# A change to a kernel

A Trainium2 kernel in Tile. Each change is traced through the code before it is run; then its result is given, and at the end why.

## The inputs

From the reference program:

~~~python
D_MODEL = 1024
BATCH = 1
SEQ = 512
DEPTH = 2
N_MIXERS = 2
N_HEADS = 16
HEAD_DIM = D_MODEL // N_HEADS
Q_BLOCK = 128
SSM_GROUP = 16
N_GROUPS = D_MODEL // SSM_GROUP
STATE = 64
D_FF = ((8 * D_MODEL // 3 + 127) // 128) * 128
CONV_W = 3
N_ATTN = (DEPTH + 1) // 2
N_SSM = DEPTH // 2
EPS = 1e-6
DT_MIN = 1e-3
DT_MAX = 1e-1
kernel_name = "hybrid_stickbreak_s5_convffn_adaln"
_drawn_inputs = setup_inputs
def setup_inputs(seed: int = 0) -> dict:
    key = jax.random.key(seed)
    ks = iter(jax.random.split(key, 40))
    nrm = lambda shape, std: jax.random.normal(next(ks), shape, jnp.float32) * std
    D, G, P, H, F = D_MODEL, N_GROUPS, STATE, SSM_GROUP, D_FF
    n_idx = jnp.arange(P, dtype=jnp.float32)
    inp = {}
    inp["x"] = nrm((BATCH, SEQ, D), 1.0)
    inp["c"] = nrm((BATCH, D), 1.0)
    inp["norm_mix"] = 1.0 + nrm((DEPTH, D), 0.02)
    inp["norm_ffn"] = 1.0 + nrm((DEPTH, D), 0.02)
    inp["w_mod"] = nrm((DEPTH, D, 6 * D), 0.5 * D ** -0.5)
    inp["b_mod"] = nrm((DEPTH, 6 * D), 0.02)
    inp["w_qkv"] = nrm((N_ATTN, D, 3 * D), D ** -0.5)
    inp["w_o_attn"] = nrm((N_ATTN, D, D), D ** -0.5)
    inp["w_in_ssm"] = nrm((N_SSM, D, D), D ** -0.5)
    inp["a_re"] = -0.5 + nrm((N_SSM, G, P), 0.01)
    inp["a_im"] = math.pi * n_idx + nrm((N_SSM, G, P), 0.01)
    inp["log_dt"] = jax.random.uniform(next(ks), (N_SSM, G), jnp.float32,
                                       math.log(DT_MIN), math.log(DT_MAX))
    inp["b_re"] = nrm((N_SSM, G, P, H), (2 * H) ** -0.5)
    inp["b_im"] = nrm((N_SSM, G, P, H), (2 * H) ** -0.5)
    inp["c_re"] = nrm((N_SSM, G, H, P), (2 * P) ** -0.5 * 4.0)
    inp["c_im"] = nrm((N_SSM, G, H, P), (2 * P) ** -0.5 * 4.0)
    inp["d_skip"] = nrm((N_SSM, D), 1.0)
    inp["w_glu"] = nrm((N_SSM, D, D), D ** -0.5)
    inp["b_glu"] = nrm((N_SSM, D), 0.02)
    inp["w_o_ssm"] = nrm((N_SSM, D, D), D ** -0.5)
    inp["w_up"] = nrm((DEPTH, D, 2 * F), D ** -0.5)
    inp["conv_w"] = nrm((DEPTH, CONV_W, 2 * F), CONV_W ** -0.5)
    inp["conv_b"] = nrm((DEPTH, 2 * F), 0.02)
    inp["w_down"] = nrm((DEPTH, F, D), F ** -0.5)
    inp["norm_out"] = 1.0 + nrm((D,), 0.02)
    inp["w_fin"] = nrm((D, 2 * D), 0.5 * D ** -0.5)
    inp["b_fin"] = nrm((2 * D,), 0.02)
    return inp
def setup_inputs(seed=0):
    import zlib
    import numpy as np
    out = dict(_drawn_inputs(seed))
    spreads = {}
    factors = {'norm_mix': 8.0,
     'norm_ffn': 7.087,
     'a_re': 64.0,
     'b_im': 2.688,
     'c_im': 2.677,
     'b_glu': 64.0,
     'conv_b': 7.45,
     'norm_out': 8.333,
     'b_re': 2.978,
     'c_re': 2.949,
     'b_fin': 2.902}
    for name, (base, spread) in spreads.items():
        noise = np.random.default_rng([zlib.crc32(name.encode()), seed]).standard_normal(out[name].shape)
        drawn = base * np.exp(spread * noise) if base else spread * noise
        out[name] = __import__('jax').numpy.asarray(drawn.astype(out[name].dtype))
    for name, factor in factors.items():
        out[name] = (out[name] * factor).astype(out[name].dtype)
    return out
~~~

## The kernel

This version passes the check below. Parts that the changes do not touch are left out, as marked.

~~~python
import math
from contextlib import ExitStack, contextmanager
import concourse.bass as bass
import concourse.tile as tile
from concourse import mybir
F32 = mybir.dt.float32
F32R = mybir.dt.float32r
BF16 = mybir.dt.bfloat16
I32 = mybir.dt.int32
AF = mybir.ActivationFunctionType
ALU = mybir.AluOpType
PSUM = bass.MemoryType.PSUM
DRAM = bass.MemoryType.DRAM
P = 128
T = 512
D = 1024
KD = D // P
F = 2816
NF = F // P
NH = 16
HD = 64
NG = 64
NPAIR = NG // 2
GROUPS = (8, 8, 6)
CH = 8
NC = T // CH
EPS = 1e-6
# ... lines 28 to 40 stand in the diff
APIN = 7
FILL = (4, 7, 10, 14)
FILL0 = (8, 10, 12, 14)
FILL7 = (6, 9, 12, 15)
TST = (0, 2, 3)
FINK = 5
FINV = 1
FINA = 8
FINS = 8
FINT = 1
FINL = 1
FORD = (0, 1, 2, 3, 4, 5, 6, 7)
# ... lines 53 to 59 stand in the diff
TAIL = 3
# ... lines 61 to 67 stand in the diff
_COLS = [("c0", KD), ("norm_mix", 2 * KD), ("norm_ffn", 2 * KD), ("b_mod", 96), ("norm_out", KD),
         ("b_fin", 16), ("b_glu", KD), ("conv_w", 2 * 3 * 2 * NF), ("conv_b", 2 * 2 * NF),
         ("d_skip", KD), ("log_dt", NPAIR), ("a_re", NPAIR), ("a_im", NPAIR)]
_OFF = {}
_n = 0
for _k, _w in _COLS:
    _OFF[_k] = _n
# ... lines 75 to 81 left out
def _trunk(ctx, tc, I, out, tap):
    nc = tc.nc
    V, S, G, PE, SP = nc.vector, nc.scalar, nc.gpsimd, nc.tensor, nc.sync
# ... lines 85 to 91 left out
    mm = pool("mm", 6, space=PSUM)
    aux = pool("aux", 2, space=PSUM)
    dram = pool("dram", space=DRAM)
    def bank(p=None, name="ps"):
        p = p or mm
        return p.tile([P, 512], F32, tag="b", name=name)
# ... lines 98 to 104 left out
    SP.dma_start(crow, I["c"])
    for k in range(KD):
        SP.dma_start(x[k], I["xT"][k * P:(k + 1) * P, :])
# ... lines 108 to 118 left out
    pin = {"head": []}
    line = {}
    def follow(eng, fn):
        with tc.issue_after(line[eng].ins) if eng in line else ExitStack():
            line[eng] = fn()
        return line[eng]
    def load_w(src, n=D, name="w", own=None, lined=False):
        raw = wp.tile([P, D], F32, tag="wraw", bufs=3, name=name + "_r")
        if own:
            wh, wl = (own.tile([P, D], F32R, tag=name + g, name=name + g) for g in ("_h", "_l"))
        else:
            wh = wp.tile([P, D], F32R, tag="wH", bufs=NW, name=name + "_h")
            wl = wp.tile([P, D], F32R, tag="wL", bufs=NW, name=name + "_l")
        pin["load"] = SP.dma_start(raw[:, :n], src)
        order = follow if lined else lambda eng, fn: fn()
        order("S", lambda: S.activation(wh[:, :n], raw[:, :n], AF.Copy))
        pin["split"] = order("V", lambda: V.tensor_tensor(wl[:, :n], raw[:, :n], wh[:, :n].bitcast(F32), ALU.subtract))
        return wh, wl
    def mm3(ps, lhs, rhs, start, stop, pinned=False):
        (ah, al), (bh, bl) = lhs, rhs
        ins = PE.matmul(ps, ah, bh, start=start, stop=False)
        if pinned:
            tc.keep_in_program_order(ins)
        PE.matmul(ps, ah, bl, start=False, stop=False)
        PE.matmul(ps, al, bh, start=False, stop=stop)
    def head_w(srcs, nm):
        hx = ExitStack()
        own = hx.enter_context(tc.tile_pool(name=f"hw{nm}", bufs=1, side="right", reuse_waits="tile"))
        return hx, [load_w(src, name=f"{nm}{q}", own=own if q < 2 else None) for q, src in enumerate(srcs)]
    def wk(w, k):
        return w[0][:, k * P:(k + 1) * P], w[1][:, k * P:(k + 1) * P]
    raw = cp.tile([P, 112], F32, tag="modraw", name="modraw")
    mod = cp.tile([P, 112], F32, tag="mod", name="mod")
    G.memset(raw, 0.0)
    def gemv_step(col, pinned=True, w=None, load=True, lined=False):
        if w is None:
            w = gvp.tile([P, D], F32, tag="wg", bufs=2, name=f"wg{col}")
        if load:
            SP.dma_start(w, I["w_modT"][col * P:(col + 1) * P, :])
        mul = lambda: V.scalar_tensor_tensor(w, w, 1.0, cact, ALU.mult, ALU.mult, accum_out=raw[:, col:col + 1])
        ins = follow("V", mul) if lined else mul()
# ... lines 160 to 164 left out
    def mcol(l, v, j):
        return l * 48 + v * 8 + j
    bgq = []
    for l, v in [(0, 2), (0, 3), (0, 4), (0, 5)] + [(1, v) for v in range(6)] + [(2, 0), (2, 1)]:
        for j in range(KD):
            bgq.append((mcol(l, v, j), None))
        bgq.append((None, mcol(l, v, 0)))
    def bg(n, pinned=True, lined=False):
        while n > 0 and bgq:
            c, f = bgq.pop(0)
            if c is None:
                gemv_fin(f)
            else:
                gemv_step(c, pinned, lined=lined)
                n -= 1
        if bgq and bgq[0][0] is None:
            gemv_fin(bgq.pop(0)[1])
# ... lines 182 to 185 left out
    HALF = (slice(0, T // 2), slice(T // 2, T))
    FULL = slice(0, T)
    def new_acc():
        return np_.tile([P, T], F32, tag="acc", bufs=1, name="acc")
    def acc_sq(acc, k, cr=FULL):
        if k == 0:
            S.activation(acc[:, cr], x[0][:, cr], AF.Square)
        else:
            sq = np_.tile([P, T], F32, tag="sq", bufs=2, name="sq")
            S.activation(sq[:, cr], x[k][:, cr], AF.Square)
            V.tensor_tensor(acc[:, cr], acc[:, cr], sq[:, cr], ALU.add)
    def rstd_new(acc):
        return dict(acc=acc, ps=bank(aux, "stat"), dg=np_.tile([P, T], F32, tag="dg", bufs=1, name="dg"), bc={})
# ... lines 199 to 203 left out
    def rstd_y(R, cr, pinned=False, more=(), between=lambda: None):
        t0, t1 = cr.start // P, cr.stop // P
        ps = R["ps"]
        parts = [R["acc"]] + list(more)
        for q, part in enumerate(parts):
            if q:
                between()
            for i in range(t0, t1):
                ins = PE.matmul(ps[:, i:i + 1], part[:, i * P:(i + 1) * P], ones[:, 0:1], start=q == 0 and (i == t0 or len(parts) == 1), stop=q == len(parts) - 1 and (i == t1 - 1 or q == 0))
# ... lines 213 to 220 left out
        V.scalar_tensor_tensor(y, t, 1.5, y, ALU.add, ALU.mult)
        return y
    def rstd_stat(R, cr, pinned=False):
        t0, t1 = cr.start // P, cr.stop // P
        dg = R["dg"]
        y = rstd_y(R, cr, pinned)
        for i in range(t0, t1):
# ... lines 228 to 234 stand in the diff
        R["bc"][cr.start] = bc
    def new_h():
        hh = [hp_.tile([P, T], F32R, tag=f"hH{k}", name=f"hH{k}") for k in range(KD)]
        hl = [hp_.tile([P, T], F32R, tag=f"hL{k}", name=f"hL{k}") for k in range(KD)]
        return hh, hl
    def half_cols(ap, cr):
        return ap.rearrange("p (j c) -> p j c", j=CH)[:, :, cr.start // CH:cr.stop // CH]
    def norm_tile(h, k, bc, a, b, cr=FULL, pinned=False, first=None, mid=None):
# ... lines 243 to 249 stand in the diff
        keep(pin["nt"])
        if first:
            first()
        act = S.activation(hh, t, AF.Identity, bias=b[:, k:k + 1], scale=a[:, k:k + 1])
        keep(act)
        aff = S.activation(u, t, AF.Identity, bias=b[:, k:k + 1], scale=a[:, k:k + 1])
        keep(aff)
        if mid:
            mid()
        dve = V.tensor_tensor(hl, u, hf, ALU.subtract)
        keep(dve)
# ... lines 261 to 275 stand in the diff
            for ins in pin["head"][-1] if pins is None else pins:
                st.enter_context(tc.issue_after(ins.ins))
            yield
    def resid(mt, ps, gate, cr, acc2, perm, lined=False):
        xs, pv = x[mt][:, cr], ps[:, cr]
        if perm:
            xs = xs.rearrange("p (c j) -> p j c", j=CH)
            pv = half_cols(ps, cr)
        add = lambda: V.scalar_tensor_tensor(xs, pv, gate, xs, ALU.mult, ALU.add)
        follow("V", add) if lined else add()
        if acc2 is not None:
            acc_sq(acc2, mt, cr)
    def out_proj(wsrc, rhs, gcol, acc2, nm, tail=TAIL, perm=False, n=D, after=lambda: None, part=(), last=None, head=None, getw=None, step=lambda: None):
        nk = len(rhs)
        whole = KD - (tail if acc2 is not None else 0)
        lined = getw is not None
        getw = getw or (lambda mt: load_w(wsrc(mt), n=n, name=f"{nm}{mt}"))
        def cols(ap, cr):
            return half_cols(ap, cr) if perm and cr != FULL else ap[:, cr]
        def run(ps, w, cr, mid={}, k0=0, pinned=False):
            for k in range(k0, nk):
                if k in mid:
                    mid[k]()
                mm3(cols(ps, cr), wk(w, k), (cols(rhs[k][0], cr), cols(rhs[k][1], cr)), k == 0, k == nk - 1, k in mid or pinned)
        def gate(mt):
            return mod[:, gcol + mt:gcol + mt + 1]
        part = list(part)
        if not part:
            for mt in range(NHOLD):
                w, ps = getw(mt), bank(name=f"{nm}{mt}")
                for k in range(nk - 1):
                    mm3(ps, wk(w, k), rhs[k], k == 0, False, True)
                part.append((w, ps, nk - 1))
        for mt in range(whole):
            if mt < len(part):
                w, ps, k0 = part[mt]
            else:
                w, ps, k0 = getw(mt), bank(name=f"{nm}{mt}"), 0
            run(ps, w, FULL, k0=k0, pinned=mt < len(part))
            step()
            resid(mt, ps, gate(mt), FULL, acc2, perm, lined)
            after()
        ws = [(mt, getw(mt), bank(name=f"{nm}{mt}")) for mt in range(whole, KD)]
        if acc2 is None:
            return None
        if head:
            pin["hw"] = head_w(*head)
        sqrt_table()
        R = rstd_new(acc2)
        ca, cb = HALF
        for mt, w, ps in ws:
            run(ps, w, ca, pinned=True)
            resid(mt, ps, gate(mt), ca, acc2, perm)
        for q, (mt, w, ps) in enumerate(ws):
# ... lines 330 to 332 left out
            if q == 2:
                mid[MIDK if nk > 6 else MIDN] = lambda: rstd_bc(R, ca, aux, True)
            run(ps, w, cb, mid, pinned=True)
# ... lines 336 to 338 left out
            else:
                resid(mt, ps, gate(mt), cb, acc2, perm)
        return R
    def up_src(l, i, s):
        r = (l * 2 * NF + 2 * i + s) * P
        return I["w_up"][r:r + P, :]
    def ffn(l, R, prep=None, last=None, hook=lambda: None):
        b = mod[:, mcol(l, 3, 0):mcol(l, 3, 0) + KD]
        a = scale_of("norm_ffn", l, mcol(l, 4, 0))
        h = new_h()
# ... lines 349 to 356 stand in the diff
                todo += [(up_src(l, i, s), D, f"up{l}_{i}_{s}") for i in range(max(i0, 2), i0 + gn) for s in range(2)]
                todo += [(I["w_down"][(l * KD + mt) * P:(l * KD + mt + 1) * P, i0 * P:(i0 + gn) * P], gn * P, f"dn{l}_{gi}_{mt}") for mt in range(KD)]
                i0 += gn
            made = []
            def split_next(lined=True):
                if todo:
                    src, n, nm = todo.pop(0)
                    made.append(load_w(src, n=n, name=nm, lined=lined))
            def take():
                if not made:
                    split_next(False)
                return made.pop(0)
            def conv(i, s, ps):
# ... lines 370 to 374 left out
                follow("S", lambda: S.activation(ca, ps, AF.Identity, bias=small[:, cb:cb + 1], scale=tapw[2]))
                for q in (1, 2):
                    follow("V", lambda: V.scalar_tensor_tensor(ca[:, q:], ps[:, :T - q], tapw[2 - q], ca[:, q:], ALU.mult, ALU.add))
                return ca
            def unit_out(i, j, pss, nxt=lambda: None):
                cg = conv(i, 0, pss[0])
                nxt()
                follow("S", lambda: S.activation(cg, cg, AF.Silu))
                cv = conv(i, 1, pss[1])
                m = fp.tile([P, T], F32, tag="gm", bufs=1, name="gm")
                follow("V", lambda: V.tensor_tensor(m, cg, cv, ALU.mult))
# ... lines 386 to 388 left out
                follow("S", lambda: S.activation(gh, m, AF.Copy))
                follow("V", lambda: V.tensor_tensor(gl, m, gh.bitcast(F32), ALU.subtract))
                return gh, gl
            i0 = 0
            step = None
            credit = [0.0]
            def pace(us):
                credit[0] += us
                while credit[0] >= PACE:
                    credit[0] -= PACE
                    step()
            line.clear()
            for gi, gn in enumerate(GROUPS):
                gs = []
                i = i0
# ... lines 404 to 418 stand in the diff
                    pin["prep"] = [pin["split"]]
                    for q in range(2):
                        gs.append(unit_out(q, q, [hd[2 * q + s][3] for s in range(2)]))
                    i = 2
                    step = prep(fc) if prep else (lambda: None)
                for i in range(i, i0 + gn):
                    av = []
                    for s in range(2):
                        w, ps = take(), bank(name=f"up{l}_{i}_{s}")
                        for k in range(KD):
# ... lines 429 to 435 stand in the diff
                    if l == 0 and gi < 2:
                        bg(1, lined=True)
                    pace(5.4)
                head = None
                if gi == 2 and prep:
                    while step():
                        pass
                    head = [I["w_in"][bi * P:(bi + 1) * P, :] for bi in range(4)], "win"
                R2 = out_proj(lambda mt: I["w_down"][(l * KD + mt) * P:(l * KD + mt + 1) * P, i0 * P:(i0 + gn) * P], gs, mcol(l, 5, 0),
                         acc2 if gi == 2 else None, f"dn{l}_{gi}_", tail=TAIL + (FINT if last else 0), n=gn * P, after=after, last=last if gi == 2 else None, head=head,
                         getw=lambda mt: take(), step=split_next)
                i0 += gn
            while step():
                pass
        return R2
    def attention(acc, late):
        with ExitStack() as ac:
            ap = ac.enter_context(tc.tile_pool(name="attn", bufs=1, reuse_waits="tile"))
            wgs = ap.tile([P, 4, D], F32, tag="vn", name="wgs")
            def wload(v, k):
                c = mcol(0, v, k)
                pe_pin(SP.dma_start(wgs[:, (2 * k + 1 - v) % 4, :], I["w_modT"][c * P:(c + 1) * P, :]))
            wload(1, 0)
            SP.dma_start(consts, I["consts"])
            SP.dma_start(small[:, :NMOD], I["small"][:, :NMOD])
            wload(0, 0)
            a = cp.tile([P, KD], F32, tag="Amix0", name="Amix0")
            def loads(k):
# ... lines 464 to 466 left out
                pin["load"] = SP.dma_start(raw, I["w_v"][k * P:(k + 1) * P, :])
                pe_pin(pin["load"])
                return raw
            def high(k):
                w = [wp.tile([P, D], F32R, tag=f"w{g.upper()}", bufs=NW, name=f"wv{k}_{g}") for g in "hl"]
                pe_pin(S.activation(w[0], raws[k], AF.Copy))
                return w
            def gv(v, k):
                gemv_step(mcol(0, v, k), True, wgs[:, (2 * k + 1 - v) % 4, :], False)
                c = mcol(0, v, k)
# ... lines 477 to 479 left out
            def gain(k):
                wn = sm("norm_mix", k, 1)
                pe_pin(S.activation(a[:, k:k + 1], mod[:, mcol(0, 1, k):mcol(0, 1, k) + 1], AF.Identity, bias=wn, scale=wn))
            def prods(k, w):
                for i in vo:
                    nb, tt = divmod(i, 4)
                    mm3(vb[i], (h[0][k][:, tt * P:(tt + 1) * P], h[1][k][:, tt * P:(tt + 1) * P]),
                        (w[0][:, nb * 512:(nb + 1) * 512], w[1][:, nb * 512:(nb + 1) * 512]), k == 0, k == KD - 1, k == 0)
            R = rstd_new(acc)
            R["bc"] = {0: bank(aux, "rbc"), T // 2: bank(name="rbc")}
            rb = np_.tile([P, T], F32, tag="sq", bufs=2, name="rb")
            gv(1, 0)
            spare = bank(name="spare")
# ... lines 493 to 496 left out
            y = rstd_y(R, FULL, True, late)
# ... lines 498 to 500 left out
            for cr in HALF:
                pe_pin(PE.matmul(R["bc"][cr.start][:, cr], ones, R["dg"][:, cr], start=True, stop=True))
            idle(NIDLE[2])
            raw0 = wp.tile([P, D], F32, tag="wraw", bufs=3, name="wv0_r")
            pe_pin(SP.dma_start(raw0, I["w_v"][0:P, :]))
# ... lines 506 to 519 left out
            for n, i in enumerate(vo):
                vb[i] = bank(mm if n < 6 else aux, f"v{i}")
            raws = {1: loads(1)}
            SP.dma_start(small[:, NMOD:], I["small"][:, NMOD:])
            raws[2] = loads(2)
            for q, cr in enumerate(HALF):
                norm_tile(h, 0, R["bc"][cr.start], a, mod[:, 0:KD], cr, pinned=True, mid=lambda: low0(q))
            for cr in HALF:
                pe_pin(S.activation(rb[:, cr], R["bc"][cr.start][:, cr], AF.Copy))
# ... lines 529 to 531 left out
            for k in range(1, KD):
# ... lines 533 to 542 left out
                norm_tile(h, k, rb, a, mod[:, 0:KD], FULL, True, first, mid)
                prods(k, w)
                w = nxt[0]
            last_load = pin["load"]
            G.memset(maskb[:, :T - P], 0.0)
            G.tensor_scalar(maskb[:, T - P:], maskf, -1.0, 1.0, ALU.mult, ALU.add)
# ... lines 549 to 558 left out
            for b in range(2):
                for h2 in range(2):
                    G.memset(kz[b][h2][(1 - h2) * HD:(2 - h2) * HD].bitcast(F32), 0.0)
            with behind_head([last_load]):
                SP.dma_start(sV[0:1, :].rearrange("o (a b) -> (o a) b", a=16), kz[0][0][HD:HD + 16, :D // 16].bitcast(F32))
            vs = [ap.tile([P, 512], F32, tag=f"o{i}", name=f"vs{i}") for i in range(8)]
            for i in range(8):
                nb, tt = divmod(i, 4)
                SP.dma_start(sV[1 + tt * P:1 + (tt + 1) * P, nb * 512:(nb + 1) * 512], vn[:, tt, nb * 512:(nb + 1) * 512])
            for i in range(8):
                nb, tt = divmod(i, 4)
                SP.dma_start(vs[i], sV[tt * P:(tt + 1) * P, nb * 512:(nb + 1) * 512])
# ... lines 571 to 578 left out
            def proj(pr):
                units, r = [], [None, None]
                qk[pr] = r
                def unit(s, w, ps, k):
                    mm3(ps, wk(w, k), (h[0][k], h[1][k]), k == 0, k == KD - 1)
# ... lines 584 to 591 left out
                    for h2, (t, own, other) in enumerate(((st[0], lo, hi), (st[1], hi, lo))):
                        S.activation(t[own], ps[own], AF.Copy)
                        if s:
                            if DUP == "d":
                                SP.dma_start(t[other], t[own])
                            elif DUP == "s":
                                S.activation(t[other], ps[own], AF.Copy)
                            else:
                                (V if DUP == "v" else G).tensor_copy(t[other], t[own])
# ... lines 601 to 604 left out
                for nm in QK:
                    s = "qk".index(nm)
                    w = load_w(I["w_qk"][(2 * pr + s) * P:(2 * pr + s + 1) * P, :], name=f"w{nm}{pr}")
                    ps = bank(name=f"{nm}{pr}")
                    units += [lambda s=s, w=w, ps=ps, k=k: unit(s, w, ps, k) for k in range(KD)]
                return units
            def z_row(pr, i):
                qs, ks = qk[pr]
                if i == 0:
                    wts[pr] = [[None] * 4 for _ in range(2)]
# ... lines 615 to 617 left out
                for h2 in range(2):
                    z = bank(mm if (i, h2) in ZM else aux, f"z{pr}_{i}_{h2}")
# ... lines 620 to 622 left out
                    zs.append(z)
                for h2 in range(2):
                    om = ap.tile([P, T], F32, tag="om", bufs=OMB, name="om")
                    S.activation(om[:, :n], zs[h2][:, :n], AF.Sigmoid, scale=-scale)
                    pin["scan"] = V.tensor_tensor_scan(om[:, :n][:, ::-1], om[:, :n][:, ::-1], maskb[:, T - n:][:, ::-1], 1.0, ALU.mult, ALU.max)
                    wts[pr][h2][i] = om
            wT = {}
            def t_grp(pr, gi):
                js = ((0,), (1,), (2, 3))[gi]
                for h2 in range(2):
                    pt = bank(aux if pr >= TAUX else mm, name=f"t{pr}_{h2}_{gi}")
# ... lines 634 to 642 left out
                    wT[pr, h2, gi] = t
            po = {}
            def av(pr, js):
                if 0 in js:
                    po[pr] = bank(name=f"o{pr}")
                for j in js:
                    for h2 in range(2):
                        src = wT[pr, h2, min(j, 2)]
                        src = src[:, 256:384] if j == 3 else src[:, :T - j * P]
                        hd = (2 * pr + h2) * HD
                        ins = PE.matmul(po[pr][h2 * HD:(h2 + 1) * HD, j * P:], vn[:, j, hd:hd + HD], src, start=j == 0, stop=j == 3)
                        if pr >= APIN:
                            pe_pin(ins)
                if 3 in js and pr >= 6:
                    S.activation(oh[pr], po[pr], AF.Copy)
                    V.tensor_tensor(ol[pr], po[pr], oh[pr].bitcast(F32), ALU.subtract)
# ... lines 659 to 663 left out
            def window(pr, units, fill=FILL):
                n, done = len(units), 0
                pv = pr - 1
                for st, share in enumerate(fill):
                    want = -(-n * share // 16)
                    for u in units[done:want]:
                        u()
                    done = max(done, want)
                    if pv >= 0:
                        if st == TST[0]:
                            t_grp(pv, 0)
                            t_grp(pv, 1)
                        if st == TST[1]:
                            av(pv, (0, 1))
                            t_grp(pv, 2)
                        if st == TST[2]:
                            av(pv, (2, 3))
                    if pr < 8 and st < 4:
                        z_row(pr, st)
                for u in units[done:]:
                    u()
            def wsrc(mt):
                return I["w_oa"][mt * P:(mt + 1) * P, :]
            for u in proj(0):
                u()
            part = []
            for pr in range(7):
                units = proj(pr + 1)
                if pr == 6:
                    part = [[load_w(wsrc(mt), name=f"wo{mt}"), None] for mt in range(2)]
                window(pr, units, FILL if pr else FILL0)
                if pr < 5:
                    with behind_head([last_load]):
                        bg(BGA)
            oh, ol = new_h()
            def wo_unit(mt, k):
                if not k:
                    part[mt][1] = bank(name=f"wo{mt}")
                if k not in have:
                    have.add(k)
                    S.activation(oh[k], oT[k], AF.Copy)
                    V.tensor_tensor(ol[k], oT[k], oh[k].bitcast(F32), ALU.subtract)
                mm3(part[mt][1], wk(part[mt][0], k), (oh[k], ol[k]), k == 0, False, APIN < 8)
            have = {6, 7}
            def wo_units(ks, mts):
# ... lines 709 to 720 stand in the diff
    sT = dram.tile([8, P, 8, P], F32, tag="sT", name="sT")
    sR = dram.tile([8, P, 2, 256], F32, tag="sR", name="sR")
    sL = dram.tile([2, 8, NPAIR * P], F32, tag="sL", name="sL")
    decay = cp.tile([P, NPAIR], F32, tag="decay", name="decay")
    def ssm_prep(fc):
        pp = fc.enter_context(tc.tile_pool(name="prep", bufs=1, reuse_waits="tile"))
        E = G
        def cmul(orr, oi, ar, ai, br, bi, t1, t2, e=E):
# ... lines 729 to 736 left out
        def gen():
# ... lines 738 to 741 left out
            pt_ = tc1.enter_context(tc.tile_pool(name="prept", bufs=1, reuse_waits="tile"))
            def v32(tag, n=NPAIR, dt=F32):
                return pt_.tile([P, n], dt, tag=tag, name=tag)
            def expo(dst, src):
# ... lines 746 to 748 left out
                V.tensor_scalar(xx, src, -87.0, 88.0, ALU.max, ALU.min)
# ... lines 750 to 783 left out
            for q in range(4):
                for ri, u in enumerate((co, si)):
                    V.tensor_tensor(pw[:, ri, 1 << q, :], mag, u[:, q, :], ALU.mult)
# ... lines 787 to 790 left out
            for n, base in ((1, 2), (3, 4)):
                m0, m1 = (pw[:, ri, base:base + 1, :].to_broadcast([P, n, NPAIR]) for ri in range(2))
# ... lines 793 to 815 left out
            def lf_out():
                pt = bank(aux, "ptl")
# ... lines 818 to 821 left out
                SP.dma_start(sL.rearrange("r (s a) (q n) -> (a q) (r s) n", s=2, n=P), lt)
            HP = NPAIR // 2
            for hb in range(2):
                ps_ = slice(hb * HP, (hb + 1) * HP)
                tb = pt_.tile([P, 2, HP, NC], F32, tag="tb", name="tb")
                tt = pt_.tile([P, 2, HP, 32], F32, tag="tt", name="tt")
                E.memset(tb[:, 0, :, 0:1], 1.0)
                E.memset(tb[:, 1, :, 0:1], 0.0)
                for q in range(6):
                    n = 1 << q
                    e0, e1 = bcast(co[:, 3 + q, ps_], n), bcast(si[:, 3 + q, ps_], n)
                    cmul(tb[:, 0, :, n:2 * n], tb[:, 1, :, n:2 * n], tb[:, 0, :, :n], tb[:, 1, :, :n], e0, e1, tt[:, 0, :, :n], tt[:, 1, :, :n])
                    if q > 3:
                        yield
# ... lines 836 to 842 stand in the diff
            kza = pb.tile([P, 2, 112 + P], F32, tag="kz", name="kz")
            bda = pb.tile([P, 2, 2, 4, 32], F32, tag="bd", name="bd")
            E.memset(kza[:, :, :112], 0.0)
            E.memset(bda, 0.0)
            t1 = pb.tile([P, 4 * 144], F32, tag="t1", name="t1")
            t2 = pb.tile([P, 4 * 144], F32, tag="t2", name="t2")
            bb = pb.tile([P, 2, NPAIR, 16], F32, tag="bb", name="bb")
            ball = pb.tile([P, 2, NPAIR, 16], F32, tag="bl", name="ball")
            for ri in range(2):
                SP.dma_start(ball[:, ri].rearrange("p a b -> p (a b)"), I[("b_re", "b_im")[ri]])
# ... lines 853 to 855 left out
            def direct(bi, bd, cl):
                pk = bank(aux, f"pk{bi}")
                for ri in range(2):
                    for q in range(4):
                        pe_pin(PE.matmul(pk[q * 32:(q + 1) * 32, :P], bd[:, ri, q, :], cl[:, ri, q, 0:8, :].rearrange("p a h -> p (a h)"), start=ri == 0, stop=ri == 1))
# ... lines 861 to 863 left out
                for j in range(8):
                    SP.dma_start(sT[bi].rearrange("(h j) g c -> j g h c", j=8)[j], kz[:, 112 - 16 * j:240 - 16 * j])
            def held(out, in_):
                tc.keep_in_program_order(SP.dma_start(out, in_))
            def load_bl(bi):
# ... lines 869 to 871 left out
                for ri in range(2):
                    held(lam[:, ri, :], sL[ri, :, cs].rearrange("(o j) x -> o j x", o=1).to_broadcast([16, 8, 512]))
                    held(bt[:, ri, :], I[("b_reT", "b_imT")[ri]][:, cs].rearrange("h (o x) -> h o x", o=1).to_broadcast([16, 8, 512]))
                return lam, bt
            def cl_out(bi, cl):
                for ri in range(2):
                    for g2 in range(2):
                        held(sC[bi, ri * 64:ri * 64 + 64].rearrange("n (q g) c -> g n q c", g=2)[g2],
                             cl[g2 * 64:g2 * 64 + 64, ri, :, 1:, :].rearrange("n q a h -> n q (a h)"))
            owe = None
            nxt = load_bl(0)
            for bi in range(8):
# ... lines 884 to 886 left out
                bc = pb.tile([P, 2, 4, 16], F32, tag="bc", name="bc")
                for ri in range(2):
                    held(bc[:, ri].rearrange("p a b -> p (a b)"), I[("c_re", "c_im")[ri]][:, bi * 64:(bi + 1) * 64])
# ... lines 890 to 893 left out
                held(sB[bi].rearrange("p r n -> p (r n)"), bl.rearrange("p r n -> p (r n)"))
# ... lines 895 to 904 left out
                def cv(ri):
                    return bc[:, ri].rearrange("p q (o h) -> p q o h", o=1).to_broadcast([P, 4, 9, 16])
# ... lines 907 to 920 left out
            tc2.close()
        g = gen()
        def step():
            try:
                with behind_head(), behind_head(pin["prep"]):
# ... lines 926 to 932 left out
    def ssm(R):
        b = mod[:, mcol(1, 0, 0):mcol(1, 0, 0) + KD]
        a = scale_of("norm_mix", 1, mcol(1, 1, 0))
        h = new_h()
        with ExitStack() as zc:
            zp = zc.enter_context(tc.tile_pool(name="ssz", bufs=1, reuse_waits="tile"))
            zf = [zp.tile([P, T], F32, tag=f"z{k}", name=f"z{k}") for k in range(KD)]
            blk = [dict() for _ in range(8)]
            with ExitStack() as sc:
                tp = sc.enter_context(tc.tile_pool(name="sst", bufs=1, reuse_waits="tile"))
                def load_scan(bi):
# ... lines 944 to 957 stand in the diff
                    load_out(bi)
                hx, ws = pin["hw"]
                hd = [(ws[bi], bank(name=f"u{bi}")) for bi in range(4)]
                head_mm(R, h, a, b, hd)
                hx.close()
                sp = sc.enter_context(tc.tile_pool(name="ssm", bufs=1, reuse_waits="tile"))
                dense = []
                def run(n):
                    for q in range(min(n, len(dense))):
                        dense.pop(0)()
                def mm(*q, **kw):
                    pe_pin(PE.matmul(*q, **kw))
                def u_out(bi, ps):
# ... lines 971 to 975 left out
                    pin["u"] = SP.dma_start(u.rearrange("p g c -> p (g c)"), sU[bi].rearrange("j (h g) c -> h j (g c)", g=8))
                for bi in range(4):
                    u_out(bi, hd[bi][1])
                u_loads = pin["u"]
                bg(2)
# ... lines 981 to 985 left out
                def st_scan(bi):
# ... lines 987 to 990 left out
                    pv = bank(aux, name=f"pv{bi}")
                    for q in range(4):
                        for ri in range(2):
                            for g2 in range(2):
                                mm(pv[g2 * 64:g2 * 64 + 64, ri * 256 + q * 64:ri * 256 + q * 64 + 64],
                                   d["B"][:, ri, q * P + g2 * 64:q * P + g2 * 64 + 64], u[:, 2 * q + g2, :], start=True, stop=True)
# ... lines 997 to 1005 left out
                    for ri in range(2):
                        V.tensor_tensor(m1[:, ri], m1[:, ri], m2[:, ri], (ALU.add, ALU.subtract)[ri])
                        V.tensor_tensor_scan(vr[:, ri], rho, m1[:, ri], 0.0, ALU.mult, ALU.add)
# ... lines 1009 to 1011 left out
                    for ri in range(2):
                        pin["comb"] = V.tensor_tensor(s1[:, ri], s1[:, ri], s2[:, ri], (ALU.subtract, ALU.add)[ri])
                    st = d["st"] = sts[bi % 2]
                    for ri in range(2):
                        for g2 in range(2):
                            S.activation(st[ri * 64:ri * 64 + 64].rearrange("p (q g) c -> p q g c", g=2)[:, :, g2, 1:],
                                         s1[g2 * 64:g2 * 64 + 64, ri].rearrange("p (q c) -> p q c", q=4)[:, :, :NC - 1], AF.Copy)
                def st_out(bi):
                    d = blk[bi]
                    u, st = d["u"], d["st"]
                    py = bank(aux, name=f"py{bi}")
                    for src, tab in ((u, "T"), (st, "C")):
                        for q in range(4):
                            for g2 in range(2):
                                mm(py[g2 * 64:g2 * 64 + 64, q * P:(q + 1) * P], src[:, 2 * q + g2, :], d[tab][:, 2 * q + g2, :],
                                   start=tab == "T" and q == 0, stop=tab == "C" and q == 3)
# ... lines 1028 to 1038 left out
                def u_units(bi):
                    with behind_head(pin["head"][HEADW[bi - 4]]):
                        w = load_w(I["w_in"][bi * P:(bi + 1) * P, :], name=f"win{bi}")
                    ps = bank(name=f"u{bi}")
                    def unit(k):
                        mm3(ps, wk(w, k), (h[0][k], h[1][k]), k == 0, k == KD - 1, True)
# ... lines 1045 to 1047 left out
                def glu_units(k):
                    with behind_head([u_loads]):
                        w = load_w(I["w_gluk"][k * P:(k + 1) * P, :], n=NGLU * P, name=f"wglk{k}")
                    S.activation(zh[0][k], zf[k], AF.Copy)
                    V.tensor_tensor(zh[1][k], zf[k], zh[0][k].bitcast(F32), ALU.subtract)
                    dense.extend(lambda mt=mt: mm3(gb[mt], wk(w, mt), (zh[0][k], zh[1][k]), k == 0, k == KD - 1, True) for mt in range(NGLU))
                def glu_w(mt):
                    return load_w(I["w_glu"][(mt - NGLU) * P:(mt - NGLU + 1) * P, :], name=f"wgl{mt}")
                u_units(4)
                u_units(5)
                run(UPRE)
# ... lines 1059 to 1061 left out
                run(USTG[0])
                st_scan(1)
                u_units(7)
                run(USTG[1])
                pz = bank(name="pz")
                gb = None
                for s_ in range(2, 10):
# ... lines 1069 to 1087 stand in the diff
                    mm3(g5, wk(gw, k), (zh[0][k], zh[1][k]), k == 0, False, True)
                glu_units(KD - 1)
                run(100)
                mm3(g5, wk(gw, KD - 1), (zh[0][KD - 1], zh[1][KD - 1]), False, True, True)
                gb.append(g5)
            gp = zc.enter_context(tc.tile_pool(name="ssg", bufs=1, reuse_waits="tile"))
            gz = []
            for mt in range(KD):
                if mt < len(gb):
                    ps = gb[mt]
                else:
                    w = glu_w(mt)
                    ps = bank(name=f"glu{mt}")
                    for k in range(KD):
                        mm3(ps, wk(w, k), (zh[0][k], zh[1][k]), k == 0, k == KD - 1)
                sg = gp.tile([P, T], F32, tag="sg", bufs=2, name="sgl")
                S.activation(sg, ps, AF.Sigmoid, bias=sm("b_glu", mt, 1))
                V.tensor_tensor(sg, sg, zf[mt], ALU.mult)
                gh = gp.tile([P, T], F32R, tag=f"gzH{mt}", name=f"gzH{mt}")
                gl = gp.tile([P, T], F32R, tag=f"gzL{mt}", name=f"gzL{mt}")
# ... lines 1108 to 1113 stand in the diff
        return R
    acc = new_acc()
    S.activation(crow, crow, AF.Silu)
    sqrt_table()
    pc = [bank(name=f"pc{q}") for q in range(2)]
    for q in range(2):
        pe_pin(PE.matmul(pc[q], ones[0:1, :], crow[:, q * 512:(q + 1) * 512], start=True, stop=True))
    late = []
    for k in range(KD):
        sq = acc if k == 0 else np_.tile([P, T], F32, tag=("sq", "nt1")[k % 2], bufs=2, name="sq")
        S.activation(sq, x[k], AF.Square)
        if k >= NACC:
            late.append(sq)
# ... lines 1127 to 1132 left out
    R = attention(acc, late)
    for k in range(KD):
        tap(f"x1_{k}", x[k])
    R = ffn(0, R, prep=ssm_prep)
    for k in range(KD):
        tap(f"x2_{k}", x[k])
    R = ssm(R)
    for k in range(KD):
        tap(f"x3_{k}", x[k])
    b = mod[:, mcol(2, 0, 0):mcol(2, 0, 0) + KD]
# ... lines 1143 to 1145 left out
    with ExitStack() as fctx:
        F_ = {}
        def hook():
            bg(1000)
            gctx.close()
            op = F_["op"] = fctx.enter_context(tc.tile_pool(name="fin", bufs=1, side="right", reuse_waits="tile"))
            F_["a"] = scale_of("norm_out", 0, mcol(2, 1, 0))
            sF = dram.tile([D], F32, tag="sF", name="sF")
            SP.dma_start(sF.rearrange("(k p) -> p k", p=P), b)
            F_["brow"] = op.tile([P, D], F32, tag="brow", name="brow")
            SP.dma_start(F_["brow"], sF.rearrange("(o d) -> o d", o=1).to_broadcast([P, D]))
        ca, cb = HALF
        def last(R):
            op, a, brow = F_["op"], F_["a"], F_["brow"]
            bcs = op.tile([P, H], F32, tag="bcs", name="bcs")
            bci = S.activation(bcs, R["bc"][0][:, ca], AF.Copy)
# ... lines 1162 to 1164 left out
            for k in range(KD - 1):
                G.tensor_scalar(xa[k], x[k][:, cb], a[:, k:k + 1], 0.0, ALU.mult, ALU.add)
            S.activation(xa[KD - 1], x[KD - 1][:, cb], AF.Copy, scale=a[:, KD - 1:KD])
            pt = [bank(name=f"fin{q}") for q in range(4)]
# ... lines 1169 to 1175 left out
            for q, k in enumerate(FORD):
                t = op.tile([P, H], F32, tag="t", bufs=4, name="ft")
                with behind_head([sqi] if k else [bci]), behind_head([R["nsd"]]) if q >= FINA else ExitStack():
                    if k < FINV:
                        V.tensor_tensor(t, x[k][:, ca], R["bc"][0][:, ca], ALU.mult)
                    else:
                        G.tensor_tensor(t, x[k][:, ca], bcs, ALU.mult)
                    if q < FINS:
                        S.activation(o2[k // 2][:, k % 2, :], t, AF.Identity, bias=b[:, k:k + 1], scale=a[:, k:k + 1])
                    else:
                        G.tensor_scalar(o2[k // 2][:, k % 2, :], t, a[:, k:k + 1], b[:, k:k + 1], ALU.mult, ALU.add)
                if FORD.index(k ^ 1) < q:
                    SP.dma_start(out_t[(k & 6) * P:((k & 6) + 2) * P, :].rearrange("(k p) t -> p k t", p=P), o2[k // 2])
            n = D // FINC
            for q in [(1, n - 1)] + [(tt, c) for tt in range(2) for c in range(n) if (tt, c) != (1, n - 1)]:
                tt, c = q
                cs = slice(c * FINC, (c + 1) * FINC)
                src = pt[2 * tt + c * FINC // 512][:, c * FINC % 512:c * FINC % 512 + FINC]
                o = op.tile([P, FINC], F32, tag="on", bufs=2 * n, name="fn")
                if q == (1, n - 1) and FINL:
                    S.activation(o, src, AF.Copy, scale=y[:, tt:tt + 1])
                    G.tensor_tensor(o, o, brow[:, cs], ALU.add)
                else:
                    V.scalar_tensor_tensor(o, src, y[:, tt:tt + 1], brow[:, cs], ALU.mult, ALU.add)
                SP.dma_start(out_n[tt * P:(tt + 1) * P, cs], o)
        ffn(1, R, last=last, hook=hook)
def _layout(i):
# ... lines 1203 to 1236 left out
    up = [pack(i["w_up"][l]).reshape(2, NF, P, D).transpose(1, 0, 2, 3).reshape(2 * F, D) for l in range(2)]
    glu = i["w_glu"][0][perm][:, perm]
    a = {
        "xT": i["x"][0].T,
        "c": i["c"],
        "small": np.concatenate([small[k] for k, _ in _COLS], axis=1),
# ... lines 1243 to 1251 left out
        "w_up": np.concatenate(up, axis=0),
# ... lines 1253 to 1276 left out
~~~

## The check

Each version is built for the chip and then run in the instruction-level simulator with its race detector on. The run must end, and the outputs must be finite and agree with the reference within bounds. A version can fail by a data race, a semaphore race, a deadlock, NaN or inf, wrong values, a read of memory that it has not written, or a refusal by the build. The simulator fills memory that was never written with NaN and refuses most reads of bytes that still belong to an earlier tile. Tile gives a tile its slot at its first write; tiles of one tag take their slots in the order in which the code first writes them, while other ready work may be reordered; a deadlock over slots is found when the kernel is built.

## Change 1, to the kernel above

~~~diff
--- before.py
+++ after.py
@@ -28,13 +28,14 @@
 NW = 5
 MIDK = 1
 STATK = 0
-HEADK = 5
+HEADK = 6
+HEADS = (1, 2)
 HEADB = (3, 2)
-HEADW = (4, 7, 10, 12)
-UPRE = 10
+HEADW = (4, 8, 11, 13)
+UPRE = 12
 NACC = 6
 NIDLE = (7, 4, 4)
-USTG = (7, 8)
+USTG = (6, 7)
 BGU = 2
 PACE = 12.0
 NHOLD = 2
@@ -53,7 +54,7 @@
 FINC = 512
 NGLU = 5
 NU = 4
-NPRE = 4
+NPRE = 3
 KPRE = 5
 NWT = 4
 MIDN = 2
@@ -61,7 +62,6 @@
 DUP = 's'
 QK = 'kq'
 BGA = 5
-BGW = 1
 ZM = ((1, 0), (1, 1), (3, 0), (3, 1))
 OMB = 9
 TAUX = 7
@@ -228,7 +228,7 @@
             ins = V.tensor_scalar(dg[:, i * P:(i + 1) * P], ident, y[:, i - t0:i - t0 + 1], None, ALU.mult)
         return ins
     def rstd_bc(R, cr, pl, pinned=False):
-        bc = R["bc"].get(0) or bank(pl, "rbc")
+        bc = bank(pl, "rbc")
         ins = PE.matmul(bc[:, cr], ones, R["dg"][:, cr], start=True, stop=True)
         if pinned:
             pe_pin(ins)
@@ -243,7 +243,9 @@
         n = cr.stop - cr.start
         t = np_.tile([P, T], F32, tag="nt1", bufs=2, name="nt1")[:, :n]
         u = np_.tile([P, T], F32, tag="nt2", bufs=1, name="nt2")[:, :n]
-        pin["nt"] = V.tensor_tensor(t, x[k][:, cr], bc[:, cr], ALU.mult)
+        for part in HALF if cr == FULL and isinstance(bc, dict) else (cr,):
+            src = bc[part.start] if isinstance(bc, dict) else bc
+            pin["nt"] = V.tensor_tensor(t[:, part.start - cr.start:part.stop - cr.start], x[k][:, part], src[:, part], ALU.mult)
         hh, hl = h[0][k][:, cr], h[1][k][:, cr]
         hf = hh.bitcast(F32)
         keep = pe_pin if pinned else lambda ins: None
@@ -261,15 +263,18 @@
         pin["head"].append([act, aff, dve])
     def head_mm(R, h, a, b, hd):
         pin["head"] = []
-        for cr in HALF + (FULL,):
-            for k in range(HEADK) if cr != FULL else range(HEADK, KD):
-                if cr.start == 0 and k == 2:
+        todo = [(k, HALF[0]) for k in range(HEADK)] + [(k, HALF[1]) for k in range(HEADK)] + [(k, FULL) for k in range(HEADK, KD)]
+        made = 0
+        for n, (k, cr) in enumerate(todo):
+            while made < (min(n + 3, HEADK) if cr == HALF[0] else n + 1):
+                norm_tile(h, todo[made][0], R["bc"], a, b, todo[made][1])
+                made += 1
+            for q, (w, ps) in enumerate(hd):
+                if cr == HALF[0] and (k, q) == HEADS:
                     rstd_stat(R, HALF[1], True)
-                norm_tile(h, k, R["bc"][0], a, b, cr)
-                for q, (w, ps) in enumerate(hd):
-                    if cr == HALF[0] and (k, q) == HEADB:
-                        rstd_bc(R, HALF[1], None, True)
-                    mm3(ps[:, cr], wk(w, k), (h[0][k][:, cr], h[1][k][:, cr]), k == 0 and cr.start == 0, k == KD - 1)
+                if cr == HALF[0] and (k, q) == HEADB:
+                    rstd_bc(R, HALF[1], mm, True)
+                mm3(ps[:, cr], wk(w, k), (h[0][k][:, cr], h[1][k][:, cr]), k == 0 and cr.start == 0, k == KD - 1)
     @contextmanager
     def behind_head(pins=None):
         with ExitStack() as st:
@@ -349,8 +354,6 @@
         acc2 = new_acc()
         with ExitStack() as fc:
             fp = fc.enter_context(tc.tile_pool(name=f"ffn{l}", bufs=1, reuse_waits="tile"))
-            def up_w(i, s):
-                return load_w(up_src(l, i, s), name=f"up{l}_{i}_{s}"), bank(name=f"up{l}_{i}_{s}")
             todo = []
             i0 = 0
             for gi, gn in enumerate(GROUPS):
@@ -404,15 +407,10 @@
                 if gi == 2:
                     hook()
                 if gi == 0:
-                    if l:
-                        hx, ws = pin["hw"]
-                        hd = [(q, s, ws[2 * q + s], bank(name=f"up{l}_{q}_{s}")) for q in range(2) for s in range(2)]
-                    else:
-                        hx = None
-                        hd = [(q, s) + up_w(q, s) for q in range(2) for s in range(2)]
+                    hx, ws = pin["hw"]
+                    hd = [(q, s, ws[2 * q + s], bank(name=f"up{l}_{q}_{s}")) for q in range(2) for s in range(2)]
                     head_mm(R, h, a, b, [q[2:] for q in hd])
-                    if hx:
-                        hx.close()
+                    hx.close()
                     for q in range(4):
                         with behind_head(pin["head"][HEADW[q]]):
                             split_next(False)
@@ -429,7 +427,7 @@
                             mm3(ps, wk(w, k), (h[0][k], h[1][k]), k == 0, k == KD - 1)
                         av.append(ps)
                     gs.append(unit_out(i, i - i0, av, split_next))
-                    if l or i - i0 < (0, 3, 4)[gi]:
+                    if l or i - i0 < (8, 0, 3)[gi]:
                         bg(BGU if l else 1, lined=True)
                     pace(11.0)
                 def after():
@@ -709,12 +707,12 @@
                 return [lambda mt=mt, k=k: wo_unit(mt, k) for k in ks for mt in mts]
             part.append([load_w(wsrc(2), name="wo2"), None])
             window(7, wo_units(range(KPRE), range(3)), FILL7)
-            part.append([load_w(wsrc(3), name="wo3"), None])
             with behind_head([pin["scan"]]):
                 bg(6, False)
-            window(8, wo_units(range(KPRE), (3,)) + wo_units(range(KPRE, 7), range(4)))
-            acc2 = new_acc()
-            R = out_proj(wsrc, list(zip(oh, ol)), mcol(0, 2, 0), acc2, "wo", part=[(w, ps, 7) for w, ps in part], after=lambda: bg(BGW))
+            window(8, wo_units(range(KPRE, 7), range(3)))
+        acc2 = new_acc()
+        R = out_proj(wsrc, list(zip(oh, ol)), mcol(0, 2, 0), acc2, "wo", part=[(w, ps, 7) for w, ps in part],
+                     head=([up_src(0, q, s) for q in range(2) for s in range(2)], "upo"))
         return R
     sB = dram.tile([8, P, 2, 512], F32, tag="sB", name="sB")
     sC = dram.tile([8, P, 8, P], F32, tag="sC", name="sC")
@@ -836,7 +834,7 @@
                     if hb == 0 and q == 4:
                         lf_out()
                 for ri in range(2):
-                    SP.dma_start(sR[hb * 4:(hb + 1) * 4, :, ri, :].rearrange("b p n -> p b n"), tb[:, ri].rearrange("p (b q) c -> p b (q c)", b=4))
+                    G.dma_start(sR[hb * 4:(hb + 1) * 4, :, ri, :].rearrange("b p n -> p b n"), tb[:, ri].rearrange("p (b q) c -> p b (q c)", b=4))
             tc1.close()
             tc2 = ExitStack()
             pb = tc2.enter_context(tc.tile_pool(name="prepb", bufs=1, reuse_waits="tile"))
@@ -944,14 +942,14 @@
                     d = blk[bi]
                     d["B"] = tp.tile([P, 2, 512], F32, tag="pB", bufs=2, name="pB")
                     d["R"] = tp.tile([P, 2, 256], F32, tag="pR", bufs=2, name="pR")
-                    SP.dma_start(d["B"].rearrange("p r n -> p (r n)"), sB[bi].rearrange("p r n -> p (r n)"))
-                    SP.dma_start(d["R"].rearrange("p r n -> p (r n)"), sR[bi].rearrange("p r n -> p (r n)"))
+                    for g, src in (("B", sB), ("R", sR)):
+                        follow("P", lambda: SP.dma_start(d[g].rearrange("p r n -> p (r n)"), src[bi].rearrange("p r n -> p (r n)")))
                 def load_out(bi):
                     d = blk[bi]
                     d["T"] = tp.tile([P, 8, P], F32, tag="pT", bufs=2, name="pT")
                     d["C"] = tp.tile([P, 8, P], F32, tag="pC", bufs=2, name="pC")
-                    SP.dma_start(d["T"].rearrange("p r n -> p (r n)"), sT[bi].rearrange("p r n -> p (r n)"))
-                    SP.dma_start(d["C"].rearrange("p r n -> p (r n)"), sC[bi].rearrange("p r n -> p (r n)"))
+                    for g, src in (("T", sT), ("C", sC)):
+                        follow("P", lambda: SP.dma_start(d[g].rearrange("p r n -> p (r n)"), src[bi].rearrange("p r n -> p (r n)")))
                 for bi in range(2):
                     load_scan(bi)
                 for bi in range(2):
@@ -1069,19 +1067,20 @@
                     st_out(s_ - 2)
                     if s_ < 8:
                         st_scan(s_)
-                        load_out(s_)
                     if s_ + 1 < 8:
                         load_scan(s_ + 1)
+                    if s_ < 8:
+                        load_out(s_)
                     if s_ > 2:
                         if s_ == 3:
                             zh = new_h()
                             gb = [bank(name=f"glu{mt}") for mt in range(NGLU)]
                         glu_units(s_ - 3)
-                    run(1)
+                    run(2)
                     st_tr(s_ - 2)
                     if s_ >= 8:
                         with behind_head([pin["comb"]]):
-                            bg(12 - s_, False)
+                            bg(3, False)
                     run(100)
                 gw, g5 = glu_w(NGLU), bank(aux, name=f"glu{NGLU}")
                 for k in range(KD - 1):
@@ -1108,6 +1107,8 @@
                 S.activation(gh, sg, AF.Copy)
                 V.tensor_tensor(gl, sg, gh.bitcast(F32), ALU.subtract)
                 gz.append((gh, gl))
+                if mt >= len(gb):
+                    bg(1)
             acc2 = new_acc()
             R = out_proj(lambda mt: I["w_os"][mt * P:(mt + 1) * P, :], gz, mcol(1, 2, 0), acc2, "wos", perm=True, after=lambda: bg(min(1, sum(q[0] is not None for q in bgq) - 24)),
                          head=([up_src(1, q, s) for q in range(2) for s in range(2)], "uph"))
~~~

### Trace

1. The diff in order.
 - Constants: `HEADK` 5→6, new `HEADS`, `HEADW` up to 13, `UPRE`, `USTG`, `NPRE` 4→3. `BGW` is removed.
 - `rstd_bc` always takes a new bank. The second half now comes from `mm`.
 - `norm_tile` accepts a dict of broadcasts and splits its multiply by half.
 - `head_mm` runs the norms up to three tiles ahead of the matmuls.
 - `ffn`: `up_w` goes, and both layers use `pin["hw"]`. The `bg` condition becomes `(8, 0, 3)[gi]`.
 - Attention: `wo3` is no longer preloaded, `out_proj` moves outside `ac`, `head=` is added, and `after=lambda: bg(BGW)` is dropped.
 - Prep: the `sR` stores move to the GpSimd queue.
 - `ssm`: loads go through `follow("P", ...)`, `load_out` comes after `load_scan`, `run(1)` becomes `run(2)`, `bg(12 - s_)` becomes `bg(3)`, and a `bg(1)` joins the glu loop for `mt >= len(gb)`.

2. Does `head_mm` index its broadcasts and pins correctly? `todo` holds 6 + 6 + 2 = 14 entries.
 - At n=0, `made` reaches 3. At n=3 it reaches 6 and stops at `HEADK`.
 - At n=1, q=2, `rstd_stat(R, HALF[1])` runs. At n=3, q=2, `rstd_bc(R, HALF[1], mm)` sets `R["bc"][256]`.
 - The first norm of half 1 is made at n=6, after that.
 - At n=12 the tile is FULL, and `norm_tile` takes `bc[0]` for columns 0:256 and `bc[256]` for 256:512.
 - `pin["head"]` gets 14 entries, so `HEADW` index 13 is the last valid one. The indices close.

3. Accumulation in the head banks. The first matmul has `start` at k=0, half 0. The Trainium skill's PSUM page says that such a matmul clears the bits of the whole bank on its quadrants, so half 1 with `start=False` overwrites its own columns first and adds later. FULL at k=6 and 7 adds onto both halves. This holds.

4. Banks. Four head banks and the half-1 `rbc` make five of the six in `mm`. The three tail banks of the preceding `out_proj` come earlier. The half-1 statistics need every tile of x, and the tail banks are released by the `resid` calls that precede those statistics. `aux` holds `stat` and the half-0 broadcast, two of two. The next `aux` user in ssm, `st_scan`, follows `head_mm`. No cycle appears in the printed lines.

5. Attention's `out_proj` outside `ac`. The three `part` weights lie in `wp`, `oh`/`ol` come from `new_h` in `hp_`, and their banks are in `mm`. `have` starts as {6, 7}; the two windows cover k 0..4 and 5..6 for mt 0..2, and `run` with k0=7 finishes. mt 3 and 4 load through `getw`. Weight slots at the tail: three `ws` and two unowned head tiles, five of `NW = 5`. `up_src` is defined in `_trunk` before the call, and `BGW` has no other printed use. `hx` is always bound by `pin["hw"]`, set by the attention call for l=0 and by the ssm call for l=1. This closes.

6. `follow("P", ...)` calls its lambda at once, so `g` and `src` are bound correctly. The DMA from `G` moves float32 to float32, which is legal there. `sR` is a tracked DRAM tile, so its readers wait.

7. The removed and changed `bg` calls. `bgq` holds twelve groups of eight steps, each closed by a `gemv_fin`, which finishes that group's columns of `mod`. Its body is left out. The order is (0,2) (0,3) (0,4) (0,5), (1,0) ... (1,5), (2,0) (2,1). Group (1,4) is the ninth, so it is finished after 72 steps. Does each reader come after its group?

8. The old count. Attention: 5 × 5 + 6 = 31, and `bg(BGW)` on `whole` = 8 − 3 = 5 tiles gives 36. ffn 0: 0 + 8 (`after`, whole=8 without `acc2`) + 3 + 8 + 4 = 23, giving 59. ssm: `bg(2)` gives 61, then 4 + 3 for s_ = 8, 9 gives 68. The five `after` calls are capped at 24 steps remaining, so they stop at 72. That is exactly the ninth group, which agrees with the constant 24 in the passing code.

9. The new count, by reader.
 - Attention ends at 31. Gate (0,2) needs 8; ffn 0 needs (0,3) and (0,4), 24. Both hold.
 - ffn 0, group 0: i runs 2..7, all below 8, so six steps give 37. Gate (0,5) needs 32, which holds.
 - `after` adds 8, giving 45. Group 1 adds 0 and 8, giving 53. Group 2 adds 3, giving 56.
 - ssm reads (1,0) and (1,1), needing 48: holds. Its gate (1,2) needs 56: holds.
 - `bg(2)` gives 58. s_ = 8 and 9 give 3 each: 64.
 - glu: `gb` has `NGLU` + 1 = 6 banks after `gb.append(g5)`, so `mt` = 6 and 7 add one each: 66.
 - `out_proj` in ssm: 30 steps remain, so `min(1, 30 - 24)` is 1. Five `after` calls, for mt 0..4, give 71 with 25 left. The tail tiles do not call `after`.

10. The reader of group nine: `ffn(1, ...)` begins with `a = scale_of("norm_ffn", l, mcol(l, 4, 0))`, on columns 80..87 of `mod`. At 71 steps the last column of that group is still queued, and the `(None, mcol(1, 4, 0))` entry behind it has not been popped. `hook` with `bg(1000)` comes only at gi == 2, and ffn 1's own `bg(BGU)` calls come after the head. `raw` has a `memset`, but `mod` has none in the printed lines. Could the dependency tracking save it? The write comes later in program order, so it becomes a write after a read, not a producer.

11. Are there other `bg` calls? Every printed call is counted. The left-out stretches of ssm, such as those around `st_scan(0)`, and the bodies of `gemv_fin` and `scale_of` are not shown. The old total landing on exactly the cap of 72 gives no sign of a hidden call, though it does not exclude one.

12. Effect: the gain `a` of ffn 1 is computed from columns of `mod` that nothing has written. The simulator holds NaN there, so `a` is NaN, and the affine activations in `norm_tile` carry it into `hh`, `u` and every matmul of the layer.

13. Weighing: the head, bank, weight-slot and DMA changes close on the printed lines. The background count falls one step short, 71 of 72, and does so on every schedule because it is program order. Forecast: NaN from the unwritten gain columns of the second ffn; an unwritten-read report is the nearest alternative name, and a left-out `bg` call is the main way to a pass.

Verdict before the run: it produces NaN or inf (chance of passing: 24 in 100).

### Result

The version read memory that it had not written, or went out of bounds.

~~~text
RuntimeError: Attempt to read data for sbuf tensor mod_108 (id: 22) accessed memory that's uninitialized
~~~

## Trying a fix

Step 10 already found this: tensor `mod_108` is `mod`, and the likely uninitialized read is that of columns 80 to 87 by `scale_of` in `ffn(1, ...)`, at 71 steps of 72. The missing step must precede that call; two capped steps per `after` supply it.

~~~diff
--- before.py
+++ after.py
@@ -1111,5 +1111,5 @@
                     bg(1)
             acc2 = new_acc()
-            R = out_proj(lambda mt: I["w_os"][mt * P:(mt + 1) * P, :], gz, mcol(1, 2, 0), acc2, "wos", perm=True, after=lambda: bg(min(1, sum(q[0] is not None for q in bgq) - 24)),
+            R = out_proj(lambda mt: I["w_os"][mt * P:(mt + 1) * P, :], gz, mcol(1, 2, 0), acc2, "wos", perm=True, after=lambda: bg(min(2, sum(q[0] is not None for q in bgq) - 24)),
                          head=([up_src(1, q, s) for q in range(2) for s in range(2)], "uph"))
         return R
~~~

The first three `after` calls take the count from 66 to 72 and pop the closing `gemv_fin`; the cap makes the last two calls add nothing. Group (1,5) is still finished by the `bg(BGU)` calls of the second ffn before its gates. The two `wg` slots are used in turn as before. A slot or bank deadlock was not checked by this run's message, so a second fault in the new head remains possible. Chance of passing: 84 in 100.

The patched version passed the check.

The pass confirms that the missing step was the fault; the simulator alone shows it, as the patched version was not run on a chip. It cures: `gemv_fin` now writes the ninth group's columns before `scale_of` reads them, and nothing of the change is given up. By the count, `bg(4, False)` in place of the `bg(3, False)` calls would also serve; it was not run. The bodies of `gemv_fin` and `scale_of` are left out, so what they write and read is taken from their calls and from the two runs. The forecast's "was not checked by this run's message" is false: a bank here is a slot of a PSUM pool too, the build finds a deadlock over slots, and the failing version was already running.

## Why change 1 failed

`bgq` is drained in program order, and a group's columns of `mod` are written by `gemv_fin` only after its eight steps, so every reader has to follow its group. The rule comes from the code's order and the message. Before the change, 68 steps and four of the five `after` calls brought the 72; after it, 66 steps and all five calls bring only 71. A chip would be harmed too: that program order computes the gain from columns of `mod` that the kernel has not yet written.

The trace in hindsight. The cause is right; steps 8 to 10 decided it, and their counts hold when recounted. The failure's name is not: step 13 says "NaN from the unwritten gain columns" and puts the unwritten read second, and step 12 has NaN carried on into "every matmul of the layer", but the run stopped at the unwritten read of `mod`.

The "up to three tiles ahead" of step 1 counts the current tile: `min(n + 3, HEADK)` makes that tile and two more, in the first half only.

Step 11 rested on left-out lines; the patched version's pass, with up to two steps per `after` call, agrees with its count. That pass also leaves steps 2 to 6 without a contrary finding in the simulator.

To carry over. When a change moves or thins the calls that drain a background queue such as `bgq`, recount the steps up to each reader of its results, including capped calls such as `bg(min(1, ... - 24))`, whose cap limits the total but does not guarantee it.
